# A change to a kernel

A Trainium2 kernel in raw Bass. Each change is traced through the code before it is run; then its result is given, and at the end why.

## The inputs

From the reference program:

~~~python
D_MODEL = 1024
BATCH = 1
SEQ = 256
DEPTH = 1
GLA_HEADS = 4
GLA_DK = 64
GLA_DV = 128
GLA_RANK = 16
GLA_TAU = 16.0
GLA_CHUNK = 64
MOBA_HEADS = 8
MOBA_HD = 64
MOBA_BLOCK = 256
MOBA_TOPK = 3
MOBA_QCHUNK = 64
ROPE_THETA = 10000.0
MIX_WIDTH = GLA_HEADS * GLA_DV + MOBA_HEADS * MOBA_HD
IN_SPLITS = (GLA_HEADS * GLA_DK, GLA_HEADS * GLA_DK, GLA_HEADS * GLA_DV, GLA_HEADS * GLA_DV,
             GLA_RANK, MOBA_HEADS * MOBA_HD, MOBA_HEADS * MOBA_HD, MOBA_HEADS * MOBA_HD)
IN_WIDTH = sum(IN_SPLITS)
PEER_HEADS = 8
PEER_NKEYS = 128
PEER_N = PEER_NKEYS * PEER_NKEYS
PEER_QDIM = 256
PEER_TOPK = 16
PEER_TOKCHUNK = 128
EPS = 1e-6
DEPTH_2 = 2
PLE_DIM = 256
BLOCK = 128
SB_HEADS = 8
SB_DIM = 64
SB_WIDTH = SB_HEADS * SB_DIM
HG_HEADS = 4
HG_DK = 128
HG_DV = 128
HG_QK = HG_HEADS * HG_DK
HG_V = HG_HEADS * HG_DV
HG_CHUNK = 64
AB_SPLITS = [SB_WIDTH] * 3 + [HG_QK] * 2 + [HG_V] * 2
AB_IN = sum(AB_SPLITS)
AB_OUT = SB_WIDTH + HG_V
SW_HEADS = 16
SW_KV_HEADS = 4
def setup_inputs(seed=0):
    out = dict(first_inputs(seed))
    for name, value in second_inputs(seed + 1).items():
        if name != "x":
            out[name + "_2"] = value
    return out
def setup_inputs(seed=0):
    import zlib
    import numpy as np
    out = dict(_drawn_inputs(seed))
    spreads = {}
    factors = {'gla_b_alpha': 2.838,
     'gla_out_norm_w': 4.944,
     'moba_q_norm_w': 8.0,
     'moba_k_norm_w': 8.0,
     'mix_scale': 5.554,
     'norm2_w': 25.589,
     'mix_norm_2': 3.925,
     'hg_out_norm_2': 7.07,
     'q_norm_2': 8.0,
     'k_norm_2': 8.0,
     'sinks_2': 64.0,
     'ffn_norm_2': 3.456,
     'ffn_conv_b_2': 3.612,
     'ple_norm_2': 64.0,
     'rel_bias_2': 4.992}
    for name, (base, spread) in spreads.items():
        noise = np.random.default_rng([zlib.crc32(name.encode()), seed]).standard_normal(out[name].shape)
        drawn = base * np.exp(spread * noise) if base else spread * noise
        out[name] = __import__('jax').numpy.asarray(drawn.astype(out[name].dtype))
    for name, factor in factors.items():
        out[name] = (out[name] * factor).astype(out[name].dtype)
    return out
~~~

## The kernel

This version passes the check below. Parts that the changes do not touch are left out, as marked.

~~~python
from contextlib import ExitStack
import numpy as np
import concourse.bass as bass
from concourse import mybir
F32 = mybir.dt.float32
F32R = mybir.dt.float32r
U32 = mybir.dt.uint32
ALU = mybir.AluOpType
ACT = mybir.ActivationFunctionType
AX = mybir.AxisListType.X
P = 128
D = 1024
S = 256
TT = S // P
KC = D // P
# ... lines 16 to 19 left out
PH, NKEYS, TOPK = 8, 128, 16
UNITS = TT * PH
SWH, SWKV, WIN, NBUCK = 16, 4, 128, 32
DFF = 2816
FT = DFF // P
LEVELS = [1, 2, 4, 8, 16, 32]
BANK = 512
PLAN = [("vecs", 1), ("norm0_0", 2), ("norm0_1", 2), ("win", 2), ("gr", 1), ("conv", 1), ("relb", 1),
# ... lines 28 to 32 left out
        ("norm2_1", 2), ("ab_0", 2), ("ab_1", 2), ("ab_2", 1), ("sb_T", 4), ("ab_2b", 1), ("sb_Z", 6), ("ab_3", 2),
        ("ab_4", 2), ("ab_5", 1), ("sb_C", 6), ("ab_5b", 1), ("ab_6", 1), ("hg_B", 2), ("hg_T", 4), ("ab_6b", 1), ("hg_suf", 2),
# ... lines 35 to 48 stand in the diff
_at = 0
for _name, _n in PLAN:
    J[_name], N[_name] = _at, _n
# ... lines 52 to 115 left out
def build(nc, a, out, at):
    ctx = ExitStack()
    with ctx:
        sems = {}
        def sem(name):
            if name not in sems:
                sems[name] = ctx.enter_context(nc.semaphore(name))
            return sems[name]
        def sb(name, shape, dt=F32):
            return ctx.enter_context(nc.sbuf_tensor(name, shape, dt))
        SLOT, HALF = 4096, 2048
        O_RAW, O_HI, O_LO, O_SCR, O_XN, O_X, O_T, O_PROJ, O_A, O_B, O_END = np.cumsum(
# ... lines 128 to 130 left out
        def place(name, shape, col, dt=F32):
            return nc.alloc_sbuf_tensor_at(name, shape, dt, offset=base + 4 * col)
        RAW = place("weights_raw", [P, 2 * SLOT], O_RAW)
        WHI = place("weights_hi", [P, 2 * SLOT], O_HI, F32R)
        WLO = place("weights_lo", [P, 2 * SLOT], O_LO, F32R)
        ROWS = place("expert_rows", [P, 6 * SLOT], O_RAW)
        SCR = place("scratch", [P, 4096], O_SCR)
# ... lines 138 to 147 stand in the diff
        PROJ_RAW = place("ple_proj_raw", [P, HALF], O_SCR + 2048)
        PROJ_HI = place("ple_proj_hi", [P, HALF], O_PROJ, F32R)
        PROJ_LO = place("ple_proj_lo", [P, HALF], O_PROJ + 2048, F32R)
        A = place("work_a", [P, 4096], O_A)
        B = place("work_b", [P, 4096], O_B)
        PHI = place("ple_hi", [P, 2, S], O_B + 1024, F32R)
        PLO = place("ple_lo", [P, 2, S], O_B + 1536, F32R)
        C = sb("consts", [P, sum(n for _, n in at.values())])
        VEC = sb("vec_cols", [P, 72])
        CONV = sb("conv_cols", [P, 2, 4 * 2 * FT])
# ... lines 158 to 161 left out
        PS = ctx.enter_context(nc.psum_tensor("ps", [P, 8, BANK], F32))
# ... lines 163 to 165 left out
        ident, cum, suf, incl, ones = (const(n) for n in ("ident", "cum", "suf", "incl", "ones"))
# ... lines 167 to 223 left out
        R = PROJ[:, 6144:7168]
# ... lines 225 to 235 left out
        r_wt = R[:, 884:892].rearrange("p (q n) -> p q n", q=2)
# ... lines 237 to 242 left out
        NU, NV = 8, 16
        ubuf = [ROWS[:, n * D:(n + 1) * D] for n in range(NU)]
        vcol = [NU + 8 * (n % 4 // 2) + 2 * (n // 4) + n % 2 for n in range(NV)]
        vbuf = [ROWS[:, c * D:(c + 1) * D] for c in vcol]
# ... lines 247 to 261 left out
        hE = (hE0, hE1, hE2, hBT, B[:, 2048:3072], A[:, 0:1024])
# ... lines 263 to 265 left out
        hT0 = SCR[:, 1024:2048]
        hKK = A[:, 3072:4096].rearrange("p (t n) -> p t n", t=TT)
# ... lines 268 to 273 stand in the diff
        bias_scratch = nc.dram_tensor("bias_scratch", (SWH, P * PER), F32, kind="Internal").ap()
        pe_done, evac_done = sem("pe_done"), sem("evac_done")
        raw_loaded = [sem(f"raw_loaded{h}") for h in range(9)]
        hi_ready = [sem(f"hi_ready{h}") for h in range(5)]
        lo_ready = [sem(f"lo_ready{h}") for h in range(5)]
        xn_ready = [sem(f"xn_ready{t}") for t in range(TT)]
        u_loaded = [sem(f"u_loaded{n}") for n in range(NU)]
        v_loaded = [sem(f"v_loaded{n}") for n in range(NV)]
# ... lines 282 to 285 left out
        FP = FT // 2
# ... lines 287 to 290 left out
        RING = 4
        UP_BODIES = FT // RING
        def halves(n):
            return (2 * n, 2 * n + 1)
# ... lines 295 to 297 left out
        def ffn_and_ple(l):
            off = 3 * l
            down = [(f"down{l}", n, (off + FT + n) % RING, down_w[l, n * 2 * P:(n + 1) * 2 * P].rearrange("(c p) n -> p c n", p=P))
                    for n in range(FP)]
            up = [(f"up{l}", n, (off + n) % RING, None) for n in range(FT)]
# ... lines 303 to 319 left out
        pieces, holder, raw_holder, uses, dmas = {}, [None] * 5, [None] * 9, [0] * 5, [0] * 9
        for name, n, h, src in PIECES:
# ... lines 322 to 324 left out
            w.cols = slice(h * HALF, (h + 1) * HALF)
            w.raw, w.hi, w.lo = (PROJ_RAW, PROJ_HI, PROJ_LO) if h == RING else (t[:, w.cols] for t in (RAW, WHI, WLO))
            if r > RING:
                w.raw = QUERY_RAW[r]
            uses[h] += 1
            dmas[r] += 2 if name.startswith("up") else 1
            w.count, w.landed = uses[h], 16 * dmas[r]
# ... lines 332 to 338 stand in the diff
                w.used = (pe_done, END[name + "_1"])
            else:
                w.used = (pe_done, tile_job(name, n // 2, 1) + 1)
            holder[h] = raw_holder[r] = (name, n)
# ... lines 343 to 348 stand in the diff
            if w.before is not None:
                eng.wait_ge(*pieces[w.before].used)
            copy(w.hi[:, :], w.raw[:, :]).then_inc(hi_ready[w.h], 1)
        def split_lo(eng, name, n):
            w = pieces[name, n]
            eng.wait_ge(raw_loaded[w.r], w.landed)
            eng.wait_ge(hi_ready[w.h], w.count)
            eng.tensor_tensor(w.lo[:, :], w.raw[:, :], w.hi[:, :].bitcast(F32), ALU.subtract).then_inc(lo_ready[w.h], 1)
# ... lines 357 to 363 left out
        def _(sp):
            def free(name, n):
                b = pieces[name, n].raw_before
                if b is not None:
                    sp.wait_ge(hi_ready[pieces[b].h], pieces[b].count)
                    sp.wait_ge(lo_ready[pieces[b].h], pieces[b].count)
            def load(name, n):
                w = pieces[name, n]
                free(name, n)
                sp.dma_start(part(w.raw, w.src.shape[1]), w.src).then_inc(raw_loaded[w.r], 16)
            sp.dma_start(C[:, 0:P], a["c_small"][:, 0:P]).then_inc(sem("ident_loaded"), 16)
            for t in range(TT):
                sp.dma_start(X[:, t, :], a["x"][0, t * P:(t + 1) * P, :]).then_inc(sem(f"x_loaded{t}"), 16)
# ... lines 377 to 383 left out
            for l in range(2):
                taps = a["ffn_conv_2"][l].rearrange("k (c p) -> (k c) p", p=P)
                sp.dma_start(CROW[2 * l][:, :], taps[0:4 * FT, :]).then_inc(sem("conv_loaded"), 16)
                sp.dma_start(CROW[2 * l + 1][0:2 * FT, :], taps[4 * FT:6 * FT, :]).then_inc(sem("conv_loaded"), 16)
# ... lines 388 to 412 left out
            load("query", 4)
            sp.wait_ge(pe_done, END["subk_rest"])
            load("query", 5)
            sp.wait_ge(*pieces["query", 1].used)
            for n in range(6, 8):
                load("query", n)
            sp.wait_ge(sem("dots_done"), 4 * UNITS - 1)
            for p in halves(0):
                load("ab", p)
            sp.wait_ge(sem("dots_done"), 4 * UNITS)
            sp.wait_ge(v_loaded[NV - 1], 16 * UNITS)
            for p in range(2, 14):
                load("ab", p)
            sp.wait_ge(sem("h_logf"), 1)
            sp.dma_start(SCR[:, 2048:2048 + 3 * P], a["c_levels"][:, 6 * P:9 * P]).then_inc(sem("spans_loaded"), 16)
            for p in halves(0):
                load("about", p)
            sp.wait_ge(pe_done, END["hg_L5"])
            sp.wait_ge(sem("h_bexp"), 1)
            for p in halves(1):
                load("about", p)
            def ffn_loads(l):
                def load_up(h, col):
                    src = up_w[l].rearrange("(c p) (g n) -> p c g n", p=P, g=2)
                    dst = RAW[:, h * HALF:(h + 1) * HALF].rearrange("p (c g n) -> p c g n", c=KC, g=2)
                    for g in range(2):
                        sp.dma_start(dst[:, :, g, :], src[:, :, g, bass.ds(col, P)]).then_inc(raw_loaded[h], 16)
# ... lines 440 to 444 left out
                with sp.Fori(1, UP_BODIES) as i:
                    for q in range(RING):
                        w = pieces[f"up{l}", q]
                        sp.wait_ge(hi_ready[w.h], i + (w.count - 1))
                        sp.wait_ge(lo_ready[w.h], i + (w.count - 1))
# ... lines 450 to 456 left out
            def ple_loads(l):
                sp.dma_start(PIN[:, l], a["p_2"][l, 0].rearrange("(t p) n -> p t n", p=P)).then_inc(sem("p_loaded"), 16)
                sp.wait_ge(sem("down_used"), (FP - 1) * l + 8)
# ... lines 460 to 474 left out
            for t in range(TT):
                sp.wait_ge(sem("ple_added"), 2 * TT + 2 * t + 2)
                sp.dma_start(out[0, t * P:(t + 1) * P, :], X[:, t, :]).then_inc(sem("out_written"), 16)
            sp.wait_ge(sem("out_written"), 16 * TT)
        @block.gpsimd
        def _(pool):
            def split(name, n):
                w = pieces[name, n]
                pool.wait_ge(raw_loaded[w.r], w.landed)
                pool.wait_ge(hi_ready[w.h], w.count)
# ... lines 485 to 487 left out
                ins.then_inc(lo_ready[w.h], 1)
# ... lines 489 to 516 left out
            def values(u, q, b, first=False):
                if not first:
                    hold("rows_summed", u * 4 + (b - 3))
                elif b == 1:
                    for p in (6, 7):
                        w = pieces["query", p]
                        pool.wait_ge(hi_ready[w.h], w.count)
                        pool.wait_ge(lo_ready[w.h], w.count)
                else:
                    pool.wait_ge(*pieces["query", (0, 1, 6, 7)[b]].used)
                for k in range(4):
# ... lines 528 to 531 left out
                    ).then_inc(v_loaded[n], 16)
            def unit(u, q, first=False, second=False):
                hold("idx_ready", u + 1)
                for b in range(4):
                    if first and b < 2:
                        for p in halves(b):
                            w = pieces["query", p]
                            pool.wait_ge(hi_ready[w.h], w.count)
                            pool.wait_ge(lo_ready[w.h], w.count)
# ... lines 541 to 550 left out
                    elif not (first or second):
                        values(u - 1, 1 - q, 3)
                if first:
                    values(u, q, 3, first)
            unit(0, 0, first=True)
            unit(1, 1, second=True)
            with pool.Fori(1, UNITS // 2) as i:
                unit(i * 2, 0)
                unit(i * 2 + 1, 1)
            values(UNITS - 1, 1, 3)
            pool.wait_ge(sem("rows_summed"), 4 * UNITS - 1)
            pool.wait_ge(sem("last_rows"), 1)
            for p in (2, 5, 7, 9, 11, 13):
                split("ab", p)
            pool.wait_ge(sem("h_sufexp"), 1)
            chunk_keys(hKST, hSF, 512, hKK)
            pool.wait_ge(sem("h_silu"), 2)
            gated_gain(HG_GAIN, proj_ab[:, :, 3072:3584])
            for l in range(2):
                for n in range(2, RING):
                    split(f"up{l}", n)
                def hidden(i, tiles):
                    for q in range(tiles):
                        pool.wait_ge(sem("silu_done"), i * RING + (FT * l + q + 1))
                        g, u = CT[:, q, 0:S], CT[:, q, S:2 * S]
                        hi = HHI[:, :, :].rearrange("p c t -> p (c t)")[:, bass.ds(i * (RING * S) + q * S, S)]
                        lo = HLO[:, :, :].rearrange("p c t -> p (c t)")[:, bass.ds(i * (RING * S) + q * S, S)]
                        pool.tensor_tensor(hi, g, u, ALU.mult).then_inc(sem("hidden_hi_ready"), 1)
                        pool.tensor_tensor(g, g, u, ALU.mult).then_inc(sem("hidden_full"), 1)
                        pool.wait_ge(sem("hidden_full"), i * RING + (FT * l + q + 1))
                        pool.wait_ge(sem("hidden_hi_ready"), i * RING + (FT * l + q + 1))
                        pool.tensor_tensor(lo, g, hi.bitcast(F32), ALU.subtract).then_inc(sem("hidden_ready"), 1)
# ... lines 583 to 596 left out
        def _(act):
# ... lines 598 to 603 left out
            def root(dst, src, n):
                root_no[0] += 1
                act.wait_ge(sem("sumsq_ready"), root_no[0])
                nc.scalar.activation(dst, src, ACT.Sqrt, bias=eps_col, scale=1.0 / n).then_inc(rstd, 1)
            def x_hi(j, col=None, pairs=PAIRS, jobs=(0, 1, 2, 3)):
                for n in jobs:
# ... lines 610 to 613 left out
                    for c in range(0 if col is None else 2):
                        f = 2 * m + c
                        ins = nc.scalar.activation(XHI[:, f, :], PS[:, (j + n) % 8, c * S:(c + 1) * S], ACT.Copy,
                                                   scale=VEC[:, col + f:col + f + 1])
# ... lines 618 to 621 left out
            def norm_root(k, t, first, second):
# ... lines 623 to 625 left out
                act.wait_ge(*first)
# ... lines 627 to 632 left out
                nc.scalar.activation(SS[:, 100 + t:101 + t], SS[:, 96 + 2 * t:97 + 2 * t], ACT.Identity, bias=eps_col,
                                     scale=1.0 / D).then_inc(sem("half_mean"), 1)
                act.wait_ge(sem("squares"), 2 * root_of)
                act.wait_ge(sem("half_mean"), root_of)
                nc.scalar.activation(SS[:, 2 + t:3 + t], SS[:, 97 + 2 * t:98 + 2 * t], ACT.Sqrt, bias=SS[:, 100 + t:101 + t],
                                     scale=1.0 / D).then_inc(sem("norm_root"), 1)
# ... lines 639 to 647 left out
            def norm_hi(k, t, parts=(0, 1)):
                for half in parts:
                    j = J[f"norm{k}_{t}"] + half
                    act.wait_ge(pe_done, j + 1)
                    for c in range(4):
                        f = 4 * half + c
                        col = NORM_COL[k] + f
                        ins = nc.scalar.activation(XHI[:, f, t * P:(t + 1) * P], PS[:, j % 8, c * P:(c + 1) * P], ACT.Copy,
                                                   scale=VEC[:, col:col + 1])
# ... lines 657 to 711 left out
            def weights_out(j, t, u=None):
                for m in range(2 * (t + 1)):
# ... lines 714 to 716 left out
                    act.copy(dst, PS[:, (j + m) % 8, :].rearrange("p (b t) -> p b t", b=4)).then_inc(evac_done, 1)
# ... lines 718 to 749 left out
            for m in range(3):
                j = J["subk_rest"] + m
                act.wait_ge(pe_done, j + 1)
                act.copy(SKT[:, 4 * m + 4:4 * m + 8, :], PS[:, j % 8, :].rearrange("p (b t) -> p b t", b=4)).then_inc(evac_done, 1)
            act.wait_ge(sem("head_done"), 2)
            act.copy(HEAD[:, 1], PS[:, J["query_0"] % 8, 0:2 * P]).then_inc(sem("head_copied"), 1)
            def query_cols(m):
# ... lines 757 to 763 left out
                act.copy(d, src.rearrange("p (c t) -> p c t", c=2)).then_inc(evac_done, 1)
# ... lines 765 to 767 left out
            def weights(u, q, b):
# ... lines 769 to 773 left out
                for k in range(4):
                    ins = nc.scalar.activation(r_wt[:, b % 2, k:k + 1], r_act[:, b % 2, k:k + 1], ACT.Copy,
                                               scale=r_gate[:, q, 4 * b + k:4 * b + k + 1])
                ins.then_inc(sem("weights_ready"), 1)
            def diag(u, b, wait=True):
                act.wait_ge(sem("weights_ready"), u * 4 + (b + 1))
                if wait:
                    act.wait_ge(sem("rows_summed"), u * 4 + (b - 1))
                for k in range(4):
                    ins = nc.scalar.activation(DIAG[:, b % 2, k, :], ident, ACT.Copy, scale=r_wt[:, b % 2, k:k + 1])
                ins.then_inc(sem("diag_ready"), 1)
            def act_unit(u, q, last=False):
                if not last:
                    gate_exp(u + 1)
                for b in range(4):
                    weights(u, q, b)
                    if not (last and b == 3):
                        diag(u, b)
            gate_exp(0)
            query_cols(1)
            query_cols(0)
            for n in range(4, 6):
                split("query", n)
                query_cols(n - 2)
            weights(0, 0, 0)
            diag(0, 0, wait=False)
# ... lines 800 to 803 left out
            diag(0, 1, wait=False)
# ... lines 805 to 817 left out
            act_unit(UNITS - 1, 1, last=True)
            for p in halves(0):
                act.wait_ge(sem("rows_summed"), 4 * UNITS - 3 + p)
                split("ab", p)
            sqrt_table()
            act.wait_ge(sem("rows_summed"), 4 * UNITS - 1)
            split("ab", 2)
            norm_hi(2, 1)
            norm_root(2, 1, added(J["peer_1"]), added(J["peer_1"] + 1))
            act.wait_ge(sem("last_rows"), 1)
            for p in range(3, 10):
                split("ab", p)
            hq, hf, hg = proj_ab[:, :, 1536:2048], proj_ab[:, :, 2048:2560], proj_ab[:, :, 3072:3584]
            for n, (z, t) in enumerate(((ZL0, L0), (Z1, L1))):
                act.wait_ge(sem("sb_z"), 4 + 2 * n)
                nc.scalar.activation(t, z, ACT.Abs).then_inc(sem("sb_abs"), 1)
            for n, t in enumerate((L0, L1)):
                act.wait_ge(sem("sb_abs"), n + 1)
                nc.scalar.activation(t, t, ACT.Exp, scale=-1.0).then_inc(sem("sb_expabs"), 1)
            for n, t in enumerate((L0, L1)):
                act.wait_ge(sem("sb_expabs"), n + 1)
                nc.scalar.activation(t, t, ACT.Ln, bias=1.0).then_inc(sem("sb_log"), 1)
# ... lines 840 to 842 left out
            nc.scalar.activation(hKK, hf, ACT.Sigmoid, scale=-1.0).then_inc(sem("h_sig"), 1)
            link(nc.scalar.activation(hLN, hLN, ACT.Exp, scale=-1.0))
            nc.scalar.activation(hLN, hLN, ACT.Ln, bias=1.0).then_inc(sem("h_log"), 1)
# ... lines 846 to 854 left out
            for n, L in enumerate(LEVELS[:3]):
# ... lines 856 to 858 left out
                nc.scalar.activation(e[:, :, 0:L], e[:, :, 0:L], ACT.Exp, scale=-1.0).then_inc(sem("h_relexp"), 1)
            act.wait_ge(evac_done, END["hg_suf"])
            nc.scalar.activation(hSF, hSF, ACT.Exp).then_inc(sem("h_sufexp"), 1)
            for n in range(3, 6):
                for m in range(2):
# ... lines 864 to 866 left out
                    nc.scalar.activation(hE[n][:, m * BANK:(m + 1) * BANK], PS[:, j % 8, :], ACT.Exp).then_inc(evac_done, 1)
            act.wait_ge(evac_done, END["ab_6b"])
            nc.scalar.activation(hg, hg, ACT.Silu).then_inc(sem("h_silu"), 1)
            for p in halves(0):
                split("about", p)
            mixed(1, "about")
            def act_ffn(l, k, name):
                j0 = J[f"up{l}"]
                residual_norm(k, name, [(f"up{l}", 0), (f"up{l}", 1)])
                def up_copy(n):
                    p, t = n % 2, n // 2
                    act.wait_ge(sem("up_tokens_done"), 4 * l + n + 1)
                    act.copy(UP_TOKENS[:, (2 * p + t) * S:(2 * p + t + 1) * S],
                             PS[:, (j0 + RING + n) % 8, 0:S]).then_inc(sem("up_copied"), 1)
                up_copy(0)
                split(f"up{l}", 2)
                up_copy(1)
                up_copy(2)
                split(f"up{l}", 3)
# ... lines 886 to 913 stand in the diff
                    split(f"down{l}", n)
            def gate_sigmoid(l, n, t):
# ... lines 916 to 919 left out
                nc.scalar.activation(GATE[:, t, n * BANK:(n + 1) * BANK], PS[:, j % 8, :], ACT.Sigmoid,
                                     scale=root_col(t)).then_inc(evac_done, 1)
# ... lines 922 to 971 left out
        def _(v):
            own, counts = [0], {}
            def step(ins, s=None, wait=True):
                s = s or "dve_chain"
                counts[s] = counts.get(s, 0) + 1
                ins.then_inc(sem(s), 1)
                if wait:
                    v.wait_ge(sem(s), counts[s])
            def bank(j):
                v.wait_ge(pe_done, j + 1)
                return PS[:, j % 8, :]
# ... lines 983 to 1094 left out
                freed(nc.vector.tensor_copy(CONV[:, :, :], bank(J["conv"])[:, 0:8 * 2 * FT].rearrange("p (l n) -> p l n", l=2)),
                      J["conv"])
# ... lines 1097 to 1253 left out
            first = PS[:, J["score_first"] % 8, :]
# ... lines 1255 to 1263 left out
            def route_stage(n, u, q, early=False):
# ... lines 1265 to 1316 left out
                elif n == 14:
                    v.sem_clear(sem("gate_step"))
                    v.wait_ge(sem("gate_exp"), u + 1)
                    nc.vector.tensor_reduce(r_sum, r_e, AX, ALU.add).then_inc(sem("gate_step"), 1)
# ... lines 1321 to 1323 left out
                elif n == 16:
                    v.wait_ge(sem("gate_step"), 2)
                    if not early:
                        v.wait_ge(sem("weights_ready"), u * 4 - 4)
# ... lines 1328 to 1391 left out
            with v.Fori(PH // 2, UNITS // 2 - 1) as i:
# ... lines 1393 to 1395 left out
                residual(J["peer_0"] + m, 0, m)
            norm_rstd(0)
            vec_unit(UNITS - 2, 0, start=False)
            norm_lo(2, 0)
            vec_unit(UNITS - 1, 1, finish=False, start=False)
            v.wait_ge(sem("rows_summed"), 4 * UNITS - 3)
            split_lo(v, "ab", 0)
            v.wait_ge(sem("weights_ready"), 4 * UNITS)
            for k in range(4):
                v.wait_ge(v_loaded[12 + k], 16 * UNITS)
                step(nc.vector.scalar_tensor_tensor(out=X[:, 1], in0=vbuf[12 + k], scalar=r_wt[:, 1, k:k + 1], in1=X[:, 1],
                                                    op0=ALU.mult, op1=ALU.add), "last_rows" if k == 3 else None)
            for m in range(2):
                residual(J["peer_1"] + m, 1, m)
            v.wait_ge(sem("rows_summed"), 4 * UNITS - 2)
            split_lo(v, "ab", 1)
            norm_lo(2, 1)
            split_lo(v, "ab", 3)
            norm_rstd(1)
            v.wait_ge(sem("norm_rstd"), rstd_no[0])
            hq, hf, hi, hg = (proj_ab[:, :, 1536 + 512 * n:2048 + 512 * n] for n in range(4))
            def h_abs():
                step(nc.vector.scalar_tensor_tensor(out=hLN, in0=hf, scalar=-1.0, in1=hf, op0=ALU.mult, op1=ALU.max), "h_abs")
            def h_log_f():
                v.wait_ge(sem("h_log"), 1)
                v.wait_ge(sem("h_sig"), 1)
                step(nc.vector.scalar_tensor_tensor(out=hf, in0=hf, scalar=0.0, in1=hLN, op0=ALU.min, op1=ALU.subtract), "h_logf")
# ... lines 1423 to 1447 left out
            def sb_logits():
                at_add = at["before_add"][0]
                for m in range(6):
                    j = J["sb_Z"] + m
                    heads, cols = (2, S) if m < 4 else (4, P)
                    add = bc(C[:, at_add:at_add + cols], heads, 1)
# ... lines 1454 to 1517 left out
            head_norm(J["hg_O"], hg, XN[:, :, 512:1024], lambda: split_lo(v, "about", 1))
            x_lo(J["mix1"])
            for p in halves(1):
                split_lo(v, "about", p)
            def vec_ffn(l, k, name):
                residual_norm(k, name, (f"up{l}", 0), (f"up{l}", 1))
                norm_lo(k, 1)
# ... lines 1525 to 1531 stand in the diff
                                v.wait_ge(sem("tap1_done"), i * RING + (FT * l + q + 1))
# ... lines 1533 to 1554 stand in the diff
                for m in range(2):
                    j = J[f"proj{l}_{t}"] + m
                    g, d = GATE[:, t, m * BANK:(m + 1) * BANK], X[:, t, m * BANK:(m + 1) * BANK]
                    v.wait_ge(evac_done, j)
                    freed(nc.vector.tensor_tensor(g, bank(j), g, ALU.mult), j, True)
                    nc.vector.tensor_tensor(d, d, g, ALU.add).then_inc(sem("ple_added"), 1)
# ... lines 1561 to 1621 left out
            first = att_no[0]
# ... lines 1623 to 1650 left out
        def _(pe):
            def bank(j):
                if j >= 8:
                    pe.wait_ge(evac_done, j - 7)
                return PS[:, j % 8, :]
# ... lines 1656 to 1689 left out
            def product(o, x, w, first, last):
                pe.matmul(o, x[0], w[0], start=first, stop=False)
                pe.matmul(o, x[0], w[1], start=False, stop=False)
# ... lines 1693 to 1698 stand in the diff
                return part(w.hi, c), part(w.lo, c)
            def dense_tile(name, n, t, x_ready=(None, None), between=None):
                j = tile_job(name, n, t)
                b = bank(j)
                for half in range(2):
# ... lines 1704 to 1707 left out
                    hi, lo = split_weights(name, 2 * n + half, 4)
# ... lines 1709 to 1731 left out
            pe.transpose(PS[:, J["vecs"], 0:72], VROW[0:72, :], ident[0:72, 0:72]).then_inc(pe_done, 1)
# ... lines 1733 to 1772 left out
            def updates(j, count, kcols, values):
                for c in range(3):
                    pe.wait_ge(sem("kst_ready"), 3 * count + c + 1)
# ... lines 1776 to 1856 left out
            def head_tokens(t, j):
                hi, lo = split_weights("query", 0, KC)
# ... lines 1859 to 1881 left out
            def queries(m):
                hi, lo = split_weights("query", m, KC)
# ... lines 1884 to 1902 left out
            for m in range(3, 8):
                queries(m)
            for m in range(1, 8):
                scores(m)
            def sum_rows(u, t, last=False):
                for b in range(3 if last else 4):
                    if last and b == 2:
                        for _ in range(4):
                            for acc in accs:
                                pe.matmul(acc[:, 0:S], zeros, C[:, 0:S], start=False, stop=False, skip_group_check=True)
                    pe.wait_ge(sem("diag_ready"), u * 4 + (b + 1))
                    for k in range(4):
                        n = 4 * b + k
                        pe.wait_ge(v_loaded[n], u * 16 + 16)
# ... lines 1917 to 1919 left out
                    ins.then_inc(sem("rows_summed"), 1)
            for t in range(TT):
# ... lines 1922 to 1931 left out
                for acc in accs:
                    pe.matmul(acc[:, 0:P], zeros, ident, start=False, stop=True, skip_group_check=True).then_inc(pe_done, 1)
            dense_tile("ab", 0, 0, normed(2, 0), lambda: norm_T(2, 1))
            dense_tile("ab", 0, 1, normed(2, 1))
            dense_chunk("ab", 1)
            dense_tile("ab", 2, 0)
            pe.wait_ge(evac_done, END["ab_1"])
            qk_T(J["sb_T"], columns(proj_ab, 0, 8))
            dense_tile("ab", 2, 1)
# ... lines 1941 to 1955 left out
            dense_tile("ab", 5, 0)
# ... lines 1957 to 1965 left out
            dense_tile("ab", 5, 1)
            dense_tile("ab", 6, 0)
# ... lines 1968 to 1982 left out
            dense_tile("ab", 6, 1)
# ... lines 1984 to 2035 left out
            outputs(J["hg_O"], 1, hgrn_values, lambda t, h, par: hQB[:, h * S + t * P + par * CH:h * S + t * P + (par + 1) * CH])
            mixed_T(1, END["sb_O"], 2)
# ... lines 2038 to 2057 stand in the diff
                def up_tiles(i, tiles, first=0, inside=None):
                    for q in range(first, tiles):
# ... lines 2060 to 2073 stand in the diff
                for p in range(2):
                    up_tokens(l, p, 1)
                up_tiles(0, RING, 2, turned)
                with pe.Fori(1, UP_BODIES) as i:
                    up_tiles(i, RING)
                up_tiles(UP_BODIES, FT % RING)
                def down_tile(n, t):
                    pe.wait_ge(sem("hidden_ready"), FT * l + 2 * n + 2)
                    hi, lo = split_weights(f"down{l}", n, 2)
# ... lines 2083 to 2103 left out
            def ple(l, k):
# ... lines 2105 to 2109 left out
                def proj(t):
                    hi, lo = split_weights(f"proj{l}", 0, 2)
# ... lines 2112 to 2199 left out
~~~

## The check

Each version is built for the chip and then run in the instruction-level simulator with its race detector on. The run must end, and the outputs must be finite and agree with the reference within bounds. A version can fail by a data race, a semaphore race, a deadlock, NaN or inf, wrong values, a read of memory that it has not written, or a refusal by the build. The simulator fills memory that was never written with NaN and refuses most reads of bytes that still belong to an earlier tile.

## Change 1, to the kernel above

~~~diff
--- before.py
+++ after.py
@@ -35,14 +35,14 @@
         ("sb_O", 2), ("hg_D", 2), ("hg_R3", 2), ("hg_L0", 2), ("hg_L1", 2), ("hg_R4", 2), ("hg_L2", 2), ("hg_U", 3), ("hg_L3", 2),
         ("hg_R5", 2), ("hg_L4", 2), ("hg_L5", 2),
         ("hg_O", 2),
-        ("mix1", 4), ("about", 3), ("norm3_0", 2), ("about_last", 1), ("norm3_1", 2), ("up0", FT),
+        ("mix1", 4), ("about", 3), ("norm3_0", 2), ("about_last", 1), ("norm3_1", 2), ("up0", 2 * FT),
         ("down0_0", 2), ("norm4_0", 2), ("down0_1", 2), ("pT0", 1), ("gate0_first", 1), ("norm4_1", 2), ("gate0_mid", 1),
         ("proj0_0", 2), ("gate0", 2), ("norm5_0", 2), ("proj0_1", 2),
         ("norm5_1", 2), ("c_first", 1), ("c", 3), ("sw_K", 2), ("c_2", 1), ("sw_Q0", 2), ("c_2b", 1),
         ("sw_L0", 2), ("sw_Q1", 2), ("sw_L1", 4), ("sw_P0", 2), ("sw_O0", 1), ("sw_L2", 2), ("sw_P1", 4), ("sw_L3", 4),
         ("sw_P2", 2), ("sw_O1", 1), ("sw_O2", 1), ("sw_P3", 4), ("mix2", 2), ("sw_O3", 1), ("mix2b", 2)]
 SW_UNITS = 4
-PLAN += [("cout", 3), ("norm6_0", 2), ("cout_last", 1), ("norm6_1", 2), ("up1", FT),
+PLAN += [("cout", 3), ("norm6_0", 2), ("cout_last", 1), ("norm6_1", 2), ("up1", 2 * FT),
          ("down1_0", 2), ("norm7_0", 2), ("down1_1", 2), ("pT1", 1), ("gate1_first", 1), ("norm7_1", 2), ("gate1_mid", 1),
          ("proj1_0", 2), ("gate1", 2), ("proj1_1", 2)]
 J, N = {}, {}
@@ -138,10 +138,11 @@
         XN = place("x_norm", [P, TT, D], O_XN)
         X = place("x_res", [P, TT, D], O_X)
         T = place("work_t", [P, KC * S], O_T)
-        XHI = place("x_normT_hi", [P, KC, S], O_T, F32R)
+        X_BOTH = place("x_normT", [P, O_B + 2048 + KC * S - O_T], O_T, F32R)
+        XHI = X_BOTH[:, 0:KC * S].rearrange("p (c t) -> p c t", c=KC)
         UP_TOKENS = XN[:, 0, :]
         XN_PLE = place("x_norm_ple", [P, TT, D], O_SCR)
-        XLO = place("x_normT_lo", [P, KC, S], O_B + 2048, F32R)
+        XLO = X_BOTH[:, O_B + 2048 - O_T:].rearrange("p (c t) -> p c t", c=KC)
         PROJ = place("proj", [P, 7168], O_PROJ)
         HHI = place("hidden_hi", [P, FT, S], O_PROJ, F32R)
         HLO = place("hidden_lo", [P, FT, S], O_SCR, F32R)
@@ -268,6 +269,7 @@
         hKST = T[:, 0:1024].rearrange("p (t n) -> p t n", t=TT)
         hSF = T[:, 1024:2048].rearrange("p (t n) -> p t n", t=TT)
         CT = A[:, 0:2048].rearrange("p (q n) -> p q n", q=4)
+        UP_SUM = A[:, 2048:4096].rearrange("p (q n) -> p q n", q=4)
         GATE = A[:, 2048:4096].rearrange("p (t n) -> p t n", t=TT)
         PIN = B[:, 0:1024].rearrange("p (l t n) -> p l t n", l=2, t=TT)
         PER = 3 * P - 1
@@ -332,7 +334,7 @@
             if name.startswith("down"):
                 w.used = (sem("down_used"), (FP - 1) * int(name[-1]) + n + 1) if n < FP - 1 else (pe_done, END[name + "_1"])
             elif name.startswith("up"):
-                w.used = (pe_done, J[name] + n + 1)
+                w.used = (pe_done, J[name] + 2 * n + 2)
             elif name == "query":
                 w.used = (pe_done, query_job(n) + 1)
             elif name.startswith("proj"):
@@ -343,6 +345,11 @@
             pieces[name, n] = w
         def part(t, c):
             return t[:, :].rearrange("p (c n) -> p c n", c=c)
+        def up_parts(j0, q):
+            b, o = (j0 + 2 * q) % 8, UP_SUM[:, q, :].rearrange("p (g t) -> p g t", g=2)
+            if b < 7:
+                return [(o, PS[:, b:b + 2, :])]
+            return [(o[:, g:g + 1, :], PS[:, (b + g) % 8:(b + g) % 8 + 1, :]) for g in range(2)]
         def split_hi(eng, copy, name, n):
             w = pieces[name, n]
             eng.wait_ge(raw_loaded[w.r], w.landed)
@@ -886,28 +893,39 @@
                 up_copy(3)
                 def step(i, tiles, more):
                     def silu(q):
-                        act.wait_ge(evac_done, i * RING + (j0 + q + 1))
+                        act.wait_ge(sem("conv_done"), i * RING + (FT * l + q + 1))
                         nc.scalar.activation(CT[:, q, 0:S], CT[:, q, 0:S], ACT.Silu).then_inc(sem("silu_done"), 1)
                     for q in range(tiles):
-                        act.wait_ge(pe_done, i * RING + (j0 + q + 1))
-                        for g in range(2):
-                            ins = nc.scalar.activation(CT[:, q, g * S:(g + 1) * S], PS[:, (j0 + q) % 8, g * S:(g + 1) * S], ACT.Identity,
-                                                       bias=CONV[:, l, bass.ds(i * RING + (3 * 2 * FT + g * FT + q), 1)],
-                                                       scale=CONV[:, l, bass.ds(i * RING + (2 * 2 * FT + g * FT + q), 1)])
-                        ins.then_inc(sem("tap2_done"), 1)
+                        if more is None or i:
+                            act.wait_ge(sem("hidden_ready"), i * RING + (FT * l + q + 1 - RING))
+                        act.wait_ge(pe_done, i * 2 * RING + (j0 + 2 * q + 2))
+                        if more is not None and i == 0 and q < 2:
+                            for o, b in up_parts(j0, q):
+                                ins = act.copy(o, b[:, :, 0:S])
+                            ins.then_inc(evac_done, 2)
+                        else:
+                            for o, b in up_parts(j0, q):
+                                ins = act.copy(o, b[:, :, S:2 * S])
+                            ins.then_inc(sem("low_copied"), 1)
                         if more is None:
                             w = pieces[f"up{l}", q]
                             act.wait_ge(raw_loaded[w.h], i * 32 + (w.landed + 32))
                             act.copy(w.hi[:, :], w.raw[:, :]).then_inc(hi_ready[w.h], 1)
                         else:
                             split(*more[q])
+                        act.wait_ge(evac_done, i * 2 * RING + (j0 + 2 * q + 2))
+                        for g in range(2):
+                            ins = nc.scalar.activation(CT[:, q, g * S:(g + 1) * S], UP_SUM[:, q, g * S:(g + 1) * S], ACT.Identity,
+                                                       bias=CONV[:, l, bass.ds(i * RING + (3 * 2 * FT + g * FT + q), 1)],
+                                                       scale=CONV[:, l, bass.ds(i * RING + (2 * 2 * FT + g * FT + q), 1)])
+                        ins.then_inc(sem("tap2_done"), 1)
                         if q:
                             silu(q - 1)
                     silu(tiles - 1)
-                    act.wait_ge(sem("hidden_ready"), i * RING + (FT * l + tiles))
-                with act.Fori(0, UP_BODIES - 1) as i:
+                ring = [(f"up{l}", n) for n in range(FT)] + [(f"down{l}", n) for n in range(FP)]
+                step(0, RING, ring[RING:])
+                with act.Fori(1, UP_BODIES - 1) as i:
                     step(i, RING, None)
-                ring = [(f"up{l}", n) for n in range(FT)] + [(f"down{l}", n) for n in range(FP)]
                 step(UP_BODIES - 1, RING, ring[RING * UP_BODIES:])
                 step(UP_BODIES, FT % RING, ring[RING * UP_BODIES + RING:])
                 for n in range(RING, FP):
@@ -1525,7 +1543,20 @@
                 j0 = J[f"up{l}"]
                 def conv(i, tiles, more):
                     for q in range(tiles):
+                        if more is None or i or q >= 2:
+                            v.wait_ge(sem("low_copied"), i * RING + ((FT - 2) * l + q - 1))
+                            for o, b in up_parts(j0, q):
+                                ins = nc.vector.tensor_tensor(o, b[:, :, 0:S], o, ALU.add)
+                            ins.then_inc(evac_done, 2)
+                        if more is None:
+                            w = pieces[f"up{l}", (q - 1) % RING]
+                            v.wait_ge(hi_ready[w.h], i + (w.count + (1 if q else 0)))
+                            nc.vector.tensor_tensor(w.lo[:, :], w.raw[:, :], w.hi[:, :].bitcast(F32),
+                                                    ALU.subtract).then_inc(lo_ready[w.h], 1)
+                        elif i or q:
+                            split_lo(v, *more[RING * (i + 1) + q - 1])
                         v.wait_ge(sem("tap2_done"), i * RING + (FT * l + q + 1))
+                        v.wait_ge(evac_done, i * 2 * RING + (j0 + 2 * q + 2))
                         for tap in (1, 0):
                             n = 2 - tap
                             if tap == 0:
@@ -1533,22 +1564,17 @@
                             for g in range(2):
                                 d = CT[:, q, g * S + n:(g + 1) * S]
                                 ins = nc.vector.scalar_tensor_tensor(
-                                    out=d, in0=PS[:, (j0 + q) % 8, g * S:(g + 1) * S - n],
+                                    out=d, in0=UP_SUM[:, q, g * S:(g + 1) * S - n],
                                     scalar=CONV[:, l, bass.ds(i * RING + (tap * 2 * FT + g * FT + q), 1)], in1=d,
                                     op0=ALU.mult, op1=ALU.add)
-                            ins.then_inc(sem("tap1_done") if tap else evac_done, 1)
-                        if more is None:
-                            w = pieces[f"up{l}", q]
-                            v.wait_ge(hi_ready[w.h], i + (w.count + 1))
-                            nc.vector.tensor_tensor(w.lo[:, :], w.raw[:, :], w.hi[:, :].bitcast(F32),
-                                                    ALU.subtract).then_inc(lo_ready[w.h], 1)
-                        else:
-                            split_lo(v, *more[q])
-                with v.Fori(0, UP_BODIES - 1) as i:
+                            ins.then_inc(sem("tap1_done") if tap else sem("conv_done"), 1)
+                ring = [(f"up{l}", n) for n in range(FT)] + [(f"down{l}", n) for n in range(FP)]
+                conv(0, RING, ring)
+                with v.Fori(1, UP_BODIES - 1) as i:
                     conv(i, RING, None)
-                ring = [(f"up{l}", n) for n in range(FT)] + [(f"down{l}", n) for n in range(FP)]
-                conv(UP_BODIES - 1, RING, ring[RING * UP_BODIES:])
-                conv(UP_BODIES, FT % RING, ring[RING * UP_BODIES + RING:])
+                conv(UP_BODIES - 1, RING, ring)
+                conv(UP_BODIES, FT % RING, ring)
+                split_lo(v, f"down{l}", RING - 1)
                 for n in range(RING, FP):
                     split_lo(v, f"down{l}", n)
             def ple_add(l, t):
@@ -1693,6 +1719,9 @@
                 return pe.matmul(o, x[1], w[0], start=False, stop=last)
             def xs(c, rows):
                 return XHI[:, c, rows], XLO[:, c, rows]
+            def x_both(c):
+                x = X_BOTH[:, c * S:(c + 1) * S]
+                return bass.AP(x.tensor, x.offset, [list(x.ap[0]), [O_B + 2048 - O_T, 2], [1, S]])
             def split_weights(name, n, c):
                 w = pieces[name, n]
                 pe.wait_ge(lo_ready[w.h], w.count)
@@ -2038,20 +2067,20 @@
             spin(J["about"], 3)
             def up_tokens(l, p, t):
                 hi, lo = split_weights(f"up{l}", p, KC)
-                b = bank(J[f"up{l}"] + RING + 2 * t + p)
+                b = bank(J[f"up{l}"] + 2 + 4 * t + p)
                 pe.wait_ge(evac_done, END[f"norm{(3, 6)[l]}_{t}"])
                 for c in range(KC):
                     ins = product(b[:, 0:S], xs(c, slice(t * P, (t + 1) * P)), (hi[:, c, :], lo[:, c, :]),
                                   c == 0, c == KC - 1)
                 ins.then_inc(sem("up_tokens_done"), 1)
             def up_columns(l, p):
-                b = bank(J[f"up{l}"] + p)
                 pe.wait_ge(sem("up_copied"), 4 * l + 3 + p)
                 for g in range(2):
+                    b = bank(J[f"up{l}"] + 2 * p + g)
                     for t in range(TT):
                         o = (2 * p + t) * S + g * P
-                        ins = pe.transpose(b[:, g * S + t * P:g * S + (t + 1) * P], UP_TOKENS[:, o:o + P], ident)
-                ins.then_inc(pe_done, 1)
+                        ins = pe.transpose(b[:, t * P:(t + 1) * P], UP_TOKENS[:, o:o + P], ident)
+                    ins.then_inc(pe_done, 1)
             residual_dense("about", 3, (END["mix1"], None), lambda: up_tokens(0, 0, 0), behind_norm=lambda: up_tokens(0, 1, 0))
             def ffn(l, k, ple):
                 j0 = J[f"up{l}"]
@@ -2060,14 +2089,15 @@
                         w = pieces[f"up{l}", q]
                         pe.wait_ge(lo_ready[w.h], i + w.count)
                         hi, lo = (part(t, KC).rearrange("p c (g n) -> p c g n", g=2) for t in (w.hi, w.lo))
-                        pe.wait_ge(evac_done, i * RING + (j0 + q - RING + 1))
                         for g in range(2):
                             if g and inside and q == first:
                                 inside()
+                            pe.wait_ge(evac_done, i * 2 * RING + (j0 + 2 * q + g - 7))
+                            b = PS[:, (j0 + 2 * q + g) % 8, :]
                             for c in range(KC):
-                                ins = product(PS[:, (j0 + q) % 8, g * S:(g + 1) * S], (hi[:, c, g, :], lo[:, c, g, :]),
-                                              xs(c, slice(0, S)), c == 0, c == KC - 1)
-                        ins.then_inc(pe_done, 1)
+                                pe.matmul(b.rearrange("p (a t) -> p a t", a=2), hi[:, c, g, :], x_both(c), start=c == 0, stop=False)
+                                ins = pe.matmul(b[:, 0:S], lo[:, c, g, :], XHI[:, c, :], start=False, stop=c == KC - 1)
+                            ins.then_inc(pe_done, 1)
                 def turned():
                     for p in range(2):
                         up_columns(l, p)
~~~

### Trace

1. Hunks in order.
- PLAN: `up0` and `up1` grow from FT=22 jobs to 44, two jobs and two banks per tile.
- Placement: `X_BOTH` spans from O_T to O_B+4096. XHI and XLO become views of it.
- `UP_SUM` = A[:, 2048:4096], four slots of 512, sharing bytes with GATE.
- `w.used` for up pieces becomes `J[name] + 2 * n + 2`.
- `up_parts` gives the bank pair of slot q.
- Act `step`: copies one part of PSUM to UP_SUM, then splits, then does tap 2 from UP_SUM. New semaphores are `low_copied` and `conv_done`.
- DVE `conv`: adds the other part, increments evac_done by 2, and splits one tile late.
- `x_both`: a two-run moving operand.
- `up_tokens`: bank changes from j0+4+2t+p to j0+2+4t+p. `up_columns`: one bank per g.
- `up_tiles`: a 512-wide hi product plus a 256-wide lo product, and one pe_done per g.

2. X_BOTH geometry. XHI keeps offset O_T, and XLO starts at O_B+2048 as before. With T=2048, PROJ=7168, A=4096 and B starting after A, the run step is 2048+7168+4096+2048=15360 elements. That is below the 32768 that the SBUF page reports as failing. Dim 0 is the partition step and later dims stay inside one row, so the operand is legal if those areas are adjacent, as the offset names suggest. The sizes passed to cumsum are left out.

3. Product in `up_tiles`. For c=0, `start=c == 0` writes all 512 columns: hi·XHI in 0:256 and hi·XLO in 256:512. Then lo·XHI accumulates in 0:256. For c=1..7 there is no start. The sum of the two halves is the old three-term product. One group has the bank to itself, so no second first_mm clears its bits. Columns 256:512 never see stop=True. The PSUM page gives `last_mm` no effect in hardware.

4. Tile banks. Tile 4i+q uses jobs j0+8i+2q and +1, so the bank does not depend on i. The PE wait for g is `i * 2 * RING + (j0 + 2 * q + g - 7)`. For i=0, q=2, g=0 it is j0-3. For i=1, q=0, g=0 it is j0+1, the evacuation of job j0. For i=5, q=1, g=1 it is j0+36, which covers job j0+35. This is correct. `up_parts` splits the pair when b=7.

5. Evacuation counts. Tiles 0 and 1: act adds 2 each. Tile 2: DVE waits low_copied ≥ 20l+1, which act raises after tile 1's copy. Tile 5 (i=1, q=1) waits 4+20l+0, the fourth copy (tiles 2,3,4,5). Tile 21 waits 20+20l. The two engines' evac_done increments stay in order, because low_copied follows act's earlier increments.

6. UP_SUM reuse. Act waits hidden_ready ≥ 22l+(tile+1-4). That needs silu_done, which needs conv_done, which follows DVE's reads of the slot. For i=0 no slot of this pass has been used. GATE comes later, after act's last silu has waited for conv_done. Taps wait evac_done ≥ j0+8i+2q+2, so the sum exists before both engines read it.

7. Splits. Act splits ring[4+q], the three loop trips do tiles 8 to 19, then come ring[20..23] and ring[24],[25]. DVE: conv(0) does ring[4],[5],[6]. Trip 1, q=0 takes slot 3 with count+1, which is ring[7]. Trip 3, q=3 is ring[18]. conv(4) does ring[19..22], conv(5) does ring[23],[24], and the last call does down 3 = ring[25]. None is skipped. The hi_ready of ring[4+q] waits for pe_done of tile q at j0+2q+2, which agrees with `w.used`.

8. Do the token banks agree with their reader? The PE writes `bank(J[f"up{l}"] + 2 + 4 * t + p)`: (t,p)=(0,0) gives j0+2, (0,1) gives j0+3, (1,0) gives j0+6, (1,1) gives j0+7. The reader on act lies outside every hunk and is printed: `PS[:, (j0 + RING + n) % 8, 0:S]`, with p=n%2 and t=n//2. It reads j0+4, j0+5, j0+6 and j0+7. The old PE formula j0+4+2t+p matched all four. Now n=2 and n=3 match, while n=0 reads bank j0+4 instead of j0+2 and n=1 reads j0+5 instead of j0+3.

9. What do those two banks hold? Counting PLAN back from j0: norm3_1 is j0-2 and j0-1, about_last is j0-3, norm3_0 is j0-5 and j0-4. So bank j0+4 holds job j0-4, the second transposed half of norm3_0, and bank j0+5 holds about_last's product. Both are written, finite data. Act copies them into UP_TOKENS as the first 128 tokens' up projection for column groups 0 and 1. `up_columns` transposes them, act stores them in UP_SUM, and the conv, silu and gate follow. Nothing recomputes tiles 0 and 1. The same mismatch occurs for l=1, where cout_last, norm6_0 and norm6_1 have the same counts.

10. Might the wrong read be a race first? The PE next writes bank j0+4 in tile 2, g=0, before `turned`. That write waits lo_ready of up piece 2. Pool's split waits hi_ready of it, and act issues `split(f"up{l}", 2)` after `up_copy(0)` on a strict FIFO, so the read is ordered first. Bank j0+5 is written at tile 2, g=1, after `inside()`, which waits up_copied ≥ 4l+4. Both are ordered. On the earlier side, act's `residual_norm` comes before up_copy. It includes the second token tile's norm, which needs about_last added by DVE, and evac_done order puts norm3_0's evacuation before that. The body is left out, but the dependency is in the data.

11. `up_columns` reuses bank j0+2 and j0+3 for p=1, where the unread token products were. Both writers are the PE, so they run in order. Act never reads the old content, so no stall arises. `bank(j0+2)` waits evac_done ≥ j0-5 and `bank(j0+3)` waits j0-4, both reachable before up_tokens' own wait on norm3_0. No cycle appears.

12. Weighing. The pipeline counts, split schedule and strided operand hold in the printed lines. The token bank mismatch happens on every schedule, is synchronised and reads finite values, so it feeds unrelated numbers into 256 gate/up columns per half for 128 tokens in both layers. The effect is far above rounding. A race report around the mistaken banks, a builder complaint over the strided operand, or a complaint over the open half-group, is possible but less supported. The forecast is wrong values.

Verdict before the run: it gives wrong values (chance of passing: 4 in 100).

### Result

The version failed with a data race.

~~~text
PsumBankConflict: PSUM bank conflict (core 0): Activation READ(ps) and the earlier PE WRITE(ps) both use PSUM bank 2, partitions 0-31, and nothing orders them: the earlier instruction is PE instruction #2395 and engine Activation is only synchronized with PE instructions through #2393.
Prior Instruction I-8539 :  PE Matmult out=[dt.float32@ps_set+1152:[[4096, 128], [1, 128]]] in=[dt.float32@consts_set:[[1302, 128], [1, 128]], dt.float32@x_norm_54_set+384:[[2048, 128], [1, 128]]] start_tensor_calc=True stop_tensor_calc=True is_transpose=True tile_size=(128, 128) tile_position=(0, 0)  update:S[pe_done]++1
Current Instruction I-2258 : ACT TensorCopy out=[dt.float32@work_a_65_set+2048:[[4096, 128], [1, 512]]] in=[dt.float32@ps_set+512:[[4096, 128], [512, 2], [1, 256]]]  update:S[evac_done]+=2
~~~

## Trying a fix

PE #2395 is the transpose from UP_TOKENS column 384 into bank 2, the second transpose of `up_columns(l, 0)`, g=1. Activation's copy of tile 0 reads banks 1 and 2, synchronized with PE only through #2393, g=0's last. `up_tiles(0, RING, 2, turned)` finishes tile 2, g=0 before `inside()`. The new per-g `ins.then_inc(pe_done, 1)` counts it first: j0+1, then column g=0 makes j0+2, the count that copy awaits. Tile 2 must count only after the four column jobs. Adding 2 at its g=1 does that and keeps the interleaving; an earlier `inside()` would lose it. Separately, step 8's mismatch stands: `up_copy` must read j0+2+4t+p. Mending the reader keeps the token banks apart from tile 2's j0+4 and j0+5.

~~~diff
--- before.py
+++ after.py
@@ -885,5 +885,5 @@
                     act.wait_ge(sem("up_tokens_done"), 4 * l + n + 1)
                     act.copy(UP_TOKENS[:, (2 * p + t) * S:(2 * p + t + 1) * S],
-                             PS[:, (j0 + RING + n) % 8, 0:S]).then_inc(sem("up_copied"), 1)
+                             PS[:, (j0 + 2 + 4 * t + p) % 8, 0:S]).then_inc(sem("up_copied"), 1)
                 up_copy(0)
                 split(f"up{l}", 2)
@@ -2098,5 +2098,7 @@
                                 pe.matmul(b.rearrange("p (a t) -> p a t", a=2), hi[:, c, g, :], x_both(c), start=c == 0, stop=False)
                                 ins = pe.matmul(b[:, 0:S], lo[:, c, g, :], XHI[:, c, :], start=False, stop=c == KC - 1)
-                            ins.then_inc(pe_done, 1)
+                            held = inside and q == first
+                            if g or not held:
+                                ins.then_inc(pe_done, 2 if held else 1)
                 def turned():
                     for p in range(2):
~~~

The column jobs now raise pe_done to j0+4 and tile 2 raises it to j0+6, so each wait at j0+2q+2 covers both banks of its tile. No printed wait needs j0+5 alone. All four token copies read the banks that PE wrote, before `up_columns` reuses j0+2 and j0+3. The total stays 44. Remaining risks are the half-group without stop, left-out bank users and overlays of UP_SUM. The recounted pipeline makes a pass likely. Chance of passing: 77 in 100.

The patched version passed the check.

The run confirms that the two mends together pass the check; neither was run alone, and the patched version was not run on a chip. Holding tile 2's first count until its second half cures the ordering fault, and the new bank index in `up_copy` mends the token mismatch. Nothing of the change is given up: `inside()` still runs between tile 2's halves. Moving `inside()` ahead of both halves was another place to mend.

## Why change 1 failed

`pe_done` counts increments in issue order, and a wait on it stands for job numbers only where the two orders agree. That rule comes from the code's own count. Before the change each tile incremented once, after g=1, so the column jobs run by `inside()` were counted before tile 2. Tile 1's wait for j0+4 was one short in the failing version too.

The second fault has its own rule: a reader must take the bank index that its writer uses, and a semaphore between them does not supply it.

The PSUM page of the Trainium skill says that two engines on one bank and quadrant at once raise `PSUM_COLLISION` and that colliding reads mostly return wrong data. A chip could therefore be harmed by the first fault too, by a collision or by a read that comes too early.

The trace in hindsight. The miss lies between steps 4 and 10. Step 4 gave each tile its job numbers and counted `evac_done` only. Step 7 accepted `J[name] + 2 * n + 2` as tile n being done, which assumes that `pe_done` rises in job order. Step 10 placed tile 2's g=0 before `turned`, but did not count its new `then_inc(pe_done, 1)`. Listing the increments in issue order against act's j0+2 shows the shortfall.

Step 12 is also wrong in saying that the pipeline counts hold in the printed lines: the `pe_done` count does not. Step 5 holds.

Steps 8 and 9 found a real second fault. The patched version does not have it, since its `up_copy` reads `(j0 + 2 + 4 * t + p) % 8`. Its effect on values was never seen, because the conflict ended the failing run first.

To carry over. When a change splits one counted completion into two and other counted work is issued between the halves, list the increments in issue order and check each waiter's threshold against that list, not against the job numbers.
